# A change to a kernel

A Trainium2 kernel in Tile. Each change is traced through the code before it is run; then its result is given, and at the end why.

## The inputs

From the reference program:

~~~python
D_MODEL = 1024
BATCH = 1
SEQ = 512
DEPTH = 1
CHUNK = 64
CONV_CH = D_MODEL
CONV_WIDTH = 31
SG_WIDTH = D_MODEL
SG_HEADS = 8
SG_HEAD_DIM = SG_WIDTH // SG_HEADS
SG_BLOCK = 128
N_GROUPS = 4
EXPERTS_PER_GROUP = 8
N_EXPERTS = N_GROUPS * EXPERTS_PER_GROUP
TOP_K = 2
D_EXPERT = D_MODEL // 2
EXPERT_BLOCK = 256
IN_COLS = 2 * CONV_CH + 2 * SG_WIDTH + 2 * D_MODEL
EPS = 1e-6
DEPTH_2 = 2
N_META = 16
MIX_WIDTH = D_MODEL
ATTN_WIDTH = MIX_WIDTH // 2
CONV_WIDTH_2 = MIX_WIDTH - ATTN_WIDTH
HEAD_DIM = 64
N_Q_HEADS = ATTN_WIDTH // HEAD_DIM
N_KV_HEADS = 2
GROUP = N_Q_HEADS // N_KV_HEADS
KV_WIDTH = N_KV_HEADS * HEAD_DIM
CONV_GROUPS = 8
CONV_K = 3
WINDOW = 128
BLOCK = 128
LEAD_PAD = BLOCK - N_META
ROPE_THETA = 500000.0
ROT_DIM = HEAD_DIM // 4
D_FF = 4 * D_MODEL
IN_WIDTH = ATTN_WIDTH + 2 * KV_WIDTH + 3 * CONV_WIDTH_2
_drawn_inputs = setup_inputs
def setup_inputs(seed=0):
    out = dict(first_inputs(seed))
    for name, value in second_inputs(seed + 1).items():
        if name != "x":
            out[name + "_2"] = value
    return out
def setup_inputs(seed=0):
    import zlib
    import numpy as np
    out = dict(_drawn_inputs(seed))
    spreads = {}
    factors = {'sg_ln_g': 8.712,
     'b_sg': 18.482,
     'b_router_group': 50.854,
     'b_router_expert': 31.675,
     'sinks_2': 8.0,
     'conv_b': 3.312,
     'conv_ln_g': 5.864,
     'conv_ln_b': 6.898,
     'b_conv_out': 2.813,
     'sg_ln_b': 23.046,
     'b_sg_out': 3.339,
     'b_out': 3.79,
     'norm_ffn_g': 5.009}
    for name, (base, spread) in spreads.items():
        noise = np.random.default_rng([zlib.crc32(name.encode()), seed]).standard_normal(out[name].shape)
        drawn = base * np.exp(spread * noise) if base else spread * noise
        out[name] = __import__('jax').numpy.asarray(drawn.astype(out[name].dtype))
    for name, factor in factors.items():
        out[name] = (out[name] * factor).astype(out[name].dtype)
    return out
~~~

## The kernel

This version passes the check below. Parts that the changes do not touch are left out, as marked.

~~~python
from collections import deque
from contextlib import ExitStack
import numpy as np
import concourse.bacc as _bacc
import concourse.bass as bass
import concourse.tile as tile
from concourse import mybir
from concourse.bass import ds
from concourse.bass_utils import run_bass_kernel_spmd
F32 = mybir.dt.float32
F32R = mybir.dt.float32r
BF16 = mybir.dt.bfloat16
# ... lines 13 to 16 left out
PSUM = bass.MemoryType.PSUM
D = 1024
KC = 8
T = 512
NT = 4
EPS = 1e-6
TAPS = 31
UNIT = 1024
NE = 32
NSTAT = 2
NHEAVY = 6
KEY = 1024
class Cols:
    def __init__(self, spec):
        self.at, n = {}, 0
# ... lines 32 to 40 left out
CS = Cols([
    ("ident", 128), ("tri", 128), ("ii", 64), ("eye32", 32), ("iota64", 64), ("iota128", 128), ("iota32", 32),
    ("g4", 4), ("e8", 8), ("sort", 32), ("cap", 32), ("off", 1), ("pid", 1), ("p64", 1),
])
C2 = Cols([("pre", 8), ("post", 8), ("mpre", 8), ("mpost", 8), ("ag", 4), ("cg", 4), ("cw", 12)])
class Stream:
    def __init__(self, nc, raw, parts, ahead):
        self.nc, self.raw, self.parts, self.ahead = nc, raw, parts, ahead
        self.todo, self.ready, self.split = deque(), deque(), 0
    def plan(self, *sources):
        self.todo.extend((s, True) for s in sources)
    def plan_raw(self, *sources):
        self.todo.extend((s, False) for s in sources)
    def _emit(self):
        nc = self.nc
        src, cut = self.todo.popleft()
        src = src() if callable(src) else src
        w = self.raw.tile([128, UNIT], F32, tag="raw", name="raw")
        nc.sync.dma_start(w, src)
        if not cut:
            self.ready.append((w, None))
            return
        hi = self.parts.tile([128, UNIT], F32R, tag="whi", name="whi")
        lo = self.parts.tile([128, UNIT], F32R, tag="wlo", name="wlo")
        nc.scalar.activation(hi, w, AF.Copy)
        nc.vector.tensor_tensor(lo, w, hi.bitcast(F32), op=ALU.subtract)
        self.ready.append((hi, lo))
        self.split += 1
    def get(self, ahead=None):
        self.prefetch(1 + (self.ahead if ahead is None else ahead))
        u = self.ready.popleft()
        if u[1] is not None:
            self.split -= 1
        return u
    def prefetch(self, n):
        while (self.split < n or not self.ready) and self.todo:
            self._emit()
class Kernel:
    def __init__(self, tc, a, dbg=None):
        self.tc, self.nc, self.a, self.dbg = tc, tc.nc, a, dbg or {}
        self.bg = deque()
    def run_bg(self, n):
        while n > 0 and self.bg:
            n -= self.bg.popleft()()
    def split(self, hi, lo, src):
        self.nc.scalar.activation(hi, src, AF.Copy)
        self.nc.vector.tensor_tensor(lo, src, hi.bitcast(F32), op=ALU.subtract)
    def mm3(self, out, whi, wlo, xhi, xlo, first, last):
        mm = self.nc.tensor.matmul
        mm(out, whi, xhi, start=first, stop=False)
        mm(out, whi, xlo, start=False, stop=False)
        mm(out, wlo, xhi, start=False, stop=last)
    def dense(self, ps, x, w=None):
        hi, lo = w or self.ws.get()
        for k in range(KC):
            s = slice(k * 128, (k + 1) * 128)
            self.mm3(ps, hi[:, s], lo[:, s], x[k][0], x[k][1], k == 0, k == KC - 1)
    def mm3x(self, out, shi, slo, whi, wlo, first, last):
        mm = self.nc.tensor.matmul
        mm(out, shi, whi, start=first, stop=False)
        mm(out, shi, wlo, start=False, stop=False)
        mm(out, slo, whi, start=False, stop=last)
    def rstd_cols(self, ps, r, tiles, acc, mean):
        nc = self.nc
        for i, (o, n) in enumerate(tiles):
            nc.tensor.matmul(ps[:n, i:i + 1], acc[:, o:o + n], mean, start=True, stop=True)
        for s in self.runs(tiles):
            n = tiles[s.start][1]
            nc.scalar.activation(r[:n, s], ps[:n, s], AF.Sqrt, bias=self.eps[:n])
            nc.vector.reciprocal(r[:n, s], r[:n, s])
    @staticmethod
    def runs(tiles):
        s = 0
        while s < len(tiles):
            e = s
            while e < len(tiles) and tiles[e][1] == tiles[s][1]:
                e += 1
            yield slice(s, e)
            s = e
    def bcast(self, ps, r, diag, tiles):
        nc = self.nc
        for i, (o, n) in enumerate(tiles):
            nc.vector.tensor_scalar(diag[:n, o:o + n], self.ident[:n, :n], r[:n, i:i + 1], None, op0=ALU.mult)
        nc.tensor.matmul(ps, self.ones, diag, start=True, stop=True)
    def consts(self, pool):
# ... lines 126 to 128 left out
        self.ident = self.cst("ident")
# ... lines 130 to 138 left out
        nc.vector.tensor_copy(self.tri_b, self.cst("tri"))
        self.cp = pool
        self.c1 = pool.tile([128, C1.n], F32, name="c1")
        nc.scalar.dma_start(self.c1, a["c1"])
        self.c2t = pool.tile([128, 2, C2.n], F32, name="c2t")
    def cst(self, name, n=None):
        o, w = CS.at[name]
        return self.cs[:, o:o + (n or w)]
    def col(self, name, i):
        o, _ = C1.at[name]
# ... lines 149 to 155 stand in the diff
        nc, tc, a, ws = self.nc, self.tc, self.a, self.ws
        chunk, bank, aux = self.chunk, self.bank, self.bank
        with ExitStack() as es:
            rp = es.enter_context(tc.tile_pool(name="rp1", bufs=1, side="right", reuse_waits="tile"))
            def tmp(name, dt=F32):
                return rp.tile([128, T], dt, tag="tmp", bufs=4, name=name)
            def small(name):
                return rp.tile([128, NT], F32, tag="small", bufs=4, name=name)
            x = []
            for c in range(0, KC, 2):
                xc = chunk("x0"), chunk("x0")
# ... lines 167 to 170 left out
            for c in range(KC):
                if c == 0:
                    nc.scalar.activation(acc, x[c], AF.Square)
                else:
                    sq = tmp("sq")
                    nc.scalar.activation(sq, x[c], AF.Square)
                    nc.vector.tensor_tensor(acc, acc, sq, op=ALU.add)
# ... lines 178 to 182 left out
            for c in range(KC):
                n = tmp("xn")
                nc.vector.scalar_tensor_tensor(n, x[c], self.col("g_mix", c), pb, op0=ALU.mult, op1=ALU.mult)
                hl = chunk("xnh", F32R), chunk("xnl", F32R)
                self.split(*hl, n)
                xn.append(hl)
            rows = {}
            for i, n in enumerate(("b_v", "ln_g", "ln_b", "b_sg")):
                for h in range(2):
                    rows[n, h] = chunk("row")
                    nc.scalar.dma_start(rows[n, h], bass.AP(
                        tensor=a["rows"].tensor, offset=a["rows"].offset + i * D + h * T, ap=[[0, 128], [1, T]]))
            wst = rp.tile([128, 8, 128], F32, name="wst")
# ... lines 196 to 232 left out
            for h in range(2):
                pv = [bank("pv") for _ in range(NT)]
                for q in range(4):
                    hi, lo = ws.get()
                    for kk in range(2):
                        k, s = 2 * q + kk, slice(kk * 512, kk * 512 + 512)
                        for t in range(NT):
                            ts = slice(t * 128, t * 128 + 128)
                            xh, xl = xn[k][0][:, ts], xn[k][1][:, ts]
# ... lines 242 to 311 left out
            state = {}
# ... lines 313 to 316 left out
            def cn_sub(c):
# ... lines 318 to 321 left out
                else:
                    sq = tmp("sq")
# ... lines 324 to 364 left out
    def mixed(self, x1, mix, rp, rt):
# ... lines 366 to 383 left out
        for c in range(KC):
# ... lines 385 to 391 left out
            else:
                sq = self.chunk("sq")
# ... lines 394 to 398 left out
    def router(self, acc, tok, pl, rp):
        nc, a = self.nc, self.a
        V, tt = nc.vector, nc.vector.tensor_tensor
# ... lines 402 to 405 left out
        def first(name, vals, m, iota, n):
            e = new(name + "_e", NT, n)
            tt(e, vals, m[:, :, None].to_broadcast([128, NT, n]), op=ALU.is_equal)
            io = iota[:, None, :].to_broadcast([128, NT, n])
# ... lines 410 to 436 left out
        V.tensor_reduce(gm, gl, op=ALU.max, axis=AX.X)
# ... lines 438 to 445 left out
        V.tensor_reduce(v1, e8, op=ALU.max, axis=AX.X)
        o1 = first("e1", e8, v1, self.cst("e8"), 8)
        V.scalar_tensor_tensor(e8, o1, -3.0e38, e8, op0=ALU.mult, op1=ALU.add)
        V.tensor_reduce(v2, e8, op=ALU.max, axis=AX.X)
# ... lines 450 to 457 left out
        tt(Ab, A[0], A[1], op=ALU.add)
        tt(As, A[0], A[1], op=ALU.add)
# ... lines 460 to 470 left out
        self.rw = rw = keep("rw", NT, 64)
# ... lines 472 to 478 left out
        def weights():
# ... lines 480 to 485 left out
            gs = new("gs", NT)
# ... lines 487 to 493 left out
        def order():
            ck = new("ck", NE)
# ... lines 496 to 504 left out
            V.tensor_scalar(perm, self.cst("iota64"), pc, None, op0=ALU.is_equal)
        def order_pe():
            po = self.bank("po")
            nc.tensor.matmul(po[:, :NE], self.cst("pid")[:NE].to_broadcast([NE, 128]), perm[:NE, :NE],
                             start=True, stop=True)
# ... lines 510 to 516 left out
            nc.scalar.activation(rwT[:64], pq[:64], AF.Copy)
            self.rwT = rwT
        def placed():
            pp = self.bank("pp")
# ... lines 521 to 523 left out
            self.rwp = keep("rwp", NT, 64)
            nc.scalar.activation(self.rwp, pp[:, :256].rearrange("p (t e) -> p t e", e=64), AF.Copy)
        kd, self.key, self.keyb = [], [], []
        def keys():
            kc = new("kc", NT, NE)
            pk_ = new("pkey", NE)
            V.tensor_scalar(pk_, pos, float(KEY), None, op0=ALU.mult)
            tt(kc, cum, pk_[:, None, :].to_broadcast([128, NT, NE]), op=ALU.add)
# ... lines 532 to 536 left out
        def keys_rows(i):
            d, pb, kb = self.chunk("kd"), self.bank("pb"), self.chunk("keyb")
            self.bcast(pb, self.key[i], d, self.TT)
            nc.scalar.activation(kb, pb, AF.Copy)
            self.keyb.append(kb)
        def overs():
            cc = new("cc", 1)
            V.scalar_tensor_tensor(junk, cnt, 1.0, self.cst("eye32"), op0=ALU.mult, op1=ALU.mult, accum_out=cc)
            pn = self.bank("pn")
            nc.tensor.matmul(pn[:, :NE], cc[:NE].to_broadcast([NE, 128]), perm[:NE, :NE], start=True, stop=True)
            over, self.nov, self.oov = new("over", NE), keep("nov", NE), keep("oov", NE)
            tt(over, pn[:, :NE], self.cst("cap"), op=ALU.subtract)
            V.tensor_scalar(self.nov, over, 0.0, None, op0=ALU.is_gt)
            for i in range(1, 4):
                V.scalar_tensor_tensor(self.nov, over, float(128 * i), self.nov, op0=ALU.is_gt, op1=ALU.add)
            self.ntot = keep("ntot", 1, dt=I32)
            with nc.allow_low_precision(reason="a small count"):
                V.tensor_reduce(self.ntot, self.nov, op=ALU.add, axis=AX.X)
        def starts(i):
            g = gt[i].rearrange("p (a b) -> p a b", b=NE)
            tt(g, self.cst("iota32")[:, None, :].to_broadcast([128, 16, NE]),
               self.cst("iota32")[:, i * 16:i * 16 + 16, None].to_broadcast([128, 16, NE]), op=ALU.is_lt)
            tt(g, g, self.nov[:, None, :].to_broadcast([128, 16, NE]), op=ALU.mult)
            V.tensor_reduce(self.oov[:, i * 16:i * 16 + 16], g, op=ALU.add, axis=AX.X)
# ... lines 561 to 567 stand in the diff
            def get():
                if p < NSTAT:
                    return we[p, j]
                if p not in state:
# ... lines 572 to 628 stand in the diff
        for c in range(KC):
            self.gather(0, c)
            if c == 1:
                lower[1]()
# ... lines 633 to 721 stand in the diff
            last = len(batch) - 1
            for n, (ys, pt) in enumerate(batch):
                yh, yl = ys[c // 4]
                s = slice((c % 4) * 128, (c % 4) * 128 + 128)
# ... lines 726 to 765 stand in the diff
        tt, ts, stt = V.tensor_tensor, V.tensor_scalar, V.scalar_tensor_tensor
        ctr = rp.tile([128, 1], F32, name="ctr")
        V.memset(ctr, 0.0)
        n = nc.values_load(self.ntot[0:1, 0:1], min_val=0, max_val=NE + 16)
        with tc.For_i(0, n, 1):
            def new(name, *shape, dt=F32):
                return rp.tile([128] + list(shape), dt, name=name)
            d, m, kk = new("od", NE), new("om", NE), new("ok", NE)
            ts(d, self.oov, ctr, -1.0, op0=ALU.subtract, op1=ALU.mult)
            tt(m, self.nov, d, op=ALU.is_gt)
            stt(m, d, 0.0, m, op0=ALU.is_ge, op1=ALU.mult)
            stt(kk, self.cst("iota32"), float(KEY), self.cst("cap"), op0=ALU.mult, op1=ALU.add)
            stt(kk, d, 128.0, kk, op0=ALU.mult, op1=ALU.add)
            key, ef, ei = new("okey", 1), new("oef", 1), new("oei", 1, dt=I32)
            stt(kk, kk, 1.0, m, op0=ALU.mult, op1=ALU.mult, accum_out=key)
            stt(m, m, 1.0, self.eo, op0=ALU.mult, op1=ALU.mult, accum_out=ef)
            V.tensor_copy(ei, ef)
            ts(ctr, ctr, 1.0, None, op0=ALU.add)
            e = nc.sync.value_load(ei[0:1, 0:1], min_val=0, max_val=NE - 1)
            io = new("oio", 128)
            ts(io, self.cst("iota128"), key, None, op0=ALU.add)
            P, Pw, Pt = self.chunk("oP"), self.chunk("oPw"), self.chunk("oPt")
            for t in range(NT):
                s = slice(t * 128, t * 128 + 128)
                k0, k1 = (self.key[i][:, t:t + 1] for i in range(2))
                w0, w1 = (self.wts[i][:, t:t + 1] for i in range(2))
                ts(P[:, s], io, k0, None, op0=ALU.is_equal)
                stt(P[:, s], io, k1, P[:, s], op0=ALU.is_equal, op1=ALU.add)
                ts(Pw[:, s], io, k0, w0, op0=ALU.is_equal, op1=ALU.mult)
                ts(Pt[:, s], io, k1, w1, op0=ALU.is_equal, op1=ALU.mult)
            tt(Pw, Pw, Pt, op=ALU.add)
            pw = self.bank("pw")
            for t in range(NT):
                mm(pw[:, 0:1], Pw[:, t * 128:t * 128 + 128], self.ones[:, 0:1], start=t == 0, stop=t == NT - 1)
            wc = new("owc", 1)
            V.tensor_copy(wc, pw[:, 0:1])
            xs = []
            for q in range(2):
                p = self.bank("pg")
                for j in range(4):
                    o = p[:, j * 128:j * 128 + 128]
                    for t in range(NT):
                        for i, src in enumerate((self.hh, self.hl)):
# ... lines 809 to 832 left out
            py = [self.bank("y0"), self.bank("y1")]
# ... lines 834 to 836 left out
            base = new("obase", 1)
            ts(base, self.cst("pid"), key, None, op0=ALU.add)
            PT = self.chunk("oPT")
            ts(PT, self.keyb[0], base, None, op0=ALU.is_equal)
            stt(PT, self.keyb[1], base, PT, op0=ALU.is_equal, op1=ALU.add)
            ys = [self.chunk("oy") for _ in range(2)]
# ... lines 843 to 848 left out
    NM = 16
    N2 = 528
    MID = 272
    T2 = ([(0, 16), (16, 128), (144, 128)], [(272, 128), (400, 128)])
    def chunk2(self, name, dt=F32):
        return self.c2.tile([128, self.N2], dt, tag="c2", bufs=42, name=name)
    def pair(self, name):
        return self.p2.tile([128, 2, 512], F32, tag="mm", bufs=3, name=name)
# ... lines 857 to 869 left out
    def products(self, units, outs, x, hook=None, order=range(KC)):
        mm = self.nc.tensor.matmul
# ... lines 872 to 884 left out
    def dense2(self, x, meta=True, hook=None):
        u, ps = self.ws.get(), self.pair("p")
        self.products([u], [self.parts(ps, meta)], x, hook)
        return self.whole(ps, meta)
    def leave(self, x, meta, evac, chain):
        us, ps = [self.ws.get() for _ in range(3)], [self.pair("p") for _ in range(3)]
        for hf in range(2):
            cols = self.half(meta, hf)
            w = cols.stop - cols.start
            for i in range(3):
# ... lines 895 to 897 left out
                self.products([us[i]], [[(ps[i][:, hf, :w], cols)]], x, hook)
                evac(i, hf, ps[i][:, hf, :w], cols)
                if hf and i == 0:
                    self.ws.prefetch(3)
    def enter(self, x, meta, chain, prep, evac, order=range(KC)):
        us, ps = [self.ws.get(2 - i) for i in range(3)], [self.pair("p") for _ in range(3)]
        for hf in range(2):
            cols = self.half(meta, hf)
            w = cols.stop - cols.start
            def hook(n):
# ... lines 908 to 912 left out
                if hf == 1 and n == 4:
                    self.ws.prefetch(1)
            self.products(us, [[(p[:, hf, :w], cols)] for p in ps], x, hook, order)
            for i in range(3):
                evac(i, hf, ps[i][:, hf, :w], cols)
        self.ws.prefetch(2)
    class Chain:
        def __init__(self, k, mean, meta, cols=None):
            self.k, self.mean, self.meta, self.cols = k, mean, meta, cols
            self.acc = [k.c2.tile([128, k.MID], F32, tag="acc", bufs=4, name="acc") for _ in range(2)]
            self.started = [False] * 2
            self.pb, self.d = [None] * 2, [None] * 2
        def view(self, hf):
            c = self.k.half(self.meta, hf)
            o = hf * self.k.MID
            return self.acc[hf][:, c.start - o:c.stop - o]
        def add(self, hf, src):
            nc, k = self.k.nc, self.k
            v = self.view(hf)
            if not self.started[hf]:
# ... lines 933 to 939 stand in the diff
        def stats(self, hf):
            k, nc = self.k, self.k.nc
            tiles = k.tiles2(self.meta, hf)
            n = len(tiles)
            pr, r = k.b2("pr"), k.c2.tile([128, 4], F32, tag="r", bufs=6, name="r")
            for i, (o, _) in enumerate(tiles):
                o -= hf * k.MID
                nc.tensor.matmul(pr[:, i:i + 1], self.acc[hf][:, o:o + 128], self.mean, start=True, stop=True)
            if self.cols:
# ... lines 949 to 957 left out
        def diag(self, hf, r, tiles):
            k, nc = self.k, self.k.nc
            self.d[hf] = d = k.c2.tile([128, k.MID], F32, tag="d", bufs=2, name="d")
            for i, (o, n) in enumerate(tiles):
                o -= hf * k.MID
                nc.vector.tensor_scalar(d[:n, o:o + n], k.ident[:n, :n], r[:n, i:i + 1], None, op0=ALU.mult)
        def spread(self, hf):
# ... lines 965 to 967 left out
            w = k.half(True, hf).stop - hf * k.MID
# ... lines 969 to 972 left out
            self.pb[hf] = pb[:, c.start - hf * k.MID:c.stop - hf * k.MID]
        def powers(self):
            k, nc = self.k, self.k.nc
            out = []
            for hf in range(2):
# ... lines 978 to 980 left out
                t = [k.c2.tile([128, 4], F32, tag="pw", bufs=4, name="pw") for _ in range(2)]
                for i, (o, _) in enumerate(tiles):
# ... lines 983 to 989 left out
    def col2(self, l, name, i):
        o, _ = C2.at[name]
        return self.c2t[:, l, o + i:o + i + 1]
    def scaled(self, hl, h, gain, cols):
        hi, lo = hl
# ... lines 995 to 999 left out
    def block2(self, h, out):
        nc, a = self.nc, self.a
        V = nc.vector
        tt, ts, stt = V.tensor_tensor, V.tensor_scalar, V.scalar_tensor_tensor
        act = nc.scalar.activation
        NM, N2 = self.NM, self.N2
# ... lines 1006 to 1020 left out
        of, op = C1.at["g_fin"][0], C2.at["pre"][0]
# ... lines 1022 to 1045 left out
        us, ps = [self.ws.get(2 - i) for i in range(3)], [self.pair("p") for _ in range(3)]
        self.products(us, [self.parts(p, True) for p in ps], aa, first)
        squares(KC - 1)
        early = []
        for p in ps:
            v, view = self.whole(p, True)
# ... lines 1052 to 1078 left out
        for l in range(2):
            last = l == 1
            meta = not last
            col = lambda n, i: self.col2(l, n, i)
            state = {}
# ... lines 1084 to 1099 left out
            later = deque()
# ... lines 1101 to 1106 left out
            def rope(raw, meta):
# ... lines 1108 to 1112 left out
                p, view = self.whole(pr, meta)
# ... lines 1114 to 1193 left out
            def tile(t):
                u = Tile()
                u.nq, u.q0 = 128, NM + t * 128
                u.k0 = 0 if t == 0 else u.q0 - 128
                u.ncol = 144 if t == 0 else 256
                u.m0 = 256 - u.ncol
                own = vtok[:, t * 128:t * 128 + 128]
                if t == 0:
                    u.blocks = [(0, NM, vmeta), (NM, 128, own)]
                else:
                    u.blocks = [(0, 128, vtok[:, t * 128 - 128:t * 128]), (128, 128, own)]
                return u
# ... lines 1206 to 1211 left out
            ca, ys = Chain(m512, meta), [None] * KC
# ... lines 1213 to 1215 left out
            def attn_out(hf, i):
                if hf == 0:
                    ys[i] = self.hl2("y")
                c = self.half(meta, hf)
                f = yA[:, i, c]
                stt(f, f, col("ag", i), ca.pb[hf], op0=ALU.mult, op1=ALU.mult)
                self.split(ys[i][0][:, c], ys[i][1][:, c], f)
# ... lines 1223 to 1243 left out
            cc, yB = [], []
            for i in range(3, 15):
                for w in work.get(i, ()):
                    w()
                hooks = {4: [lambda: ca.spread(0), lambda: attn_outs(0), lambda: attn_sum(1)]} if i == 14 else {}
                p, view = self.dense2(aa, meta if i < 6 or i == 14 else True, lambda n: [f() for f in hooks.get(n, ())])
                if i < 6:
                    raws[i - 2] = self.chunk2("e")
                    act(view(raws[i - 2]), p, AF.Copy)
                    if i == 3:
                        raws[0] = early[2]
                elif i < 10:
                    cc.append(self.chunk2("cc"))
                    act(view(cc[-1]), p, AF.Copy)
# ... lines 1258 to 1271 stand in the diff
                    tt(view(g), p, view(state["R"]), op=ALU.mult)
                    tt(view(yB[0]), view(yB[0]), view(g), op=ALU.mult)
                if later:
                    later.popleft()()
            while later:
                later.popleft()()
            cb = Chain(m512, meta)
# ... lines 1279 to 1285 stand in the diff
                if hf == 0 and i == 0:
                    ca.stats(1)
                if hf == 0 and i == 1:
                    ca.spread(1)
                    attn_outs(1)
            self.leave(aa, meta, gated, cb)
            def conv_out(hf, n):
                i = n - 4
                if i >= 0:
                    if hf == 0:
                        ys[n] = self.hl2("y")
                    c = self.half(meta, hf)
                    f = yB[i][:, c]
                    stt(f, f, col("cg", i), cb.pb[hf], op0=ALU.mult, op1=ALU.mult)
                    self.split(ys[n][0][:, c], ys[n][1][:, c], f)
            post, oo = Chain(mean, meta), [None] * KC
            def projected(i, hf, p, c):
                if hf == 0:
                    oo[i] = self.chunk2("o")
                act(oo[i][:, c], p, AF.Copy)
                post.add(hf, oo[i][:, c])
            self.enter(ys, meta, cb, conv_out, projected)
            for i in (3, 4):
                p, view = self.dense2(ys, meta)
                oo[i] = self.chunk2("o")
                act(view(oo[i]), p, AF.Copy)
                for hf in range(2):
                    post.add(hf, oo[i][:, self.half(meta, hf)])
            self.leave(ys, meta, lambda i, *v: projected(i + 5, *v), post)
            am = [None] * KC
            def added(o, chain, gain, hf, c, dst, pre):
                cols = self.half(meta, hf)
                stt(o[c][:, cols], o[c][:, cols], col(gain, c), chain.pb[hf], op0=ALU.mult, op1=ALU.mult)
                tt(h[c][:, cols], h[c][:, cols], o[c][:, cols], op=ALU.add)
                if dst is not None:
                    if hf == 0:
                        dst[c] = self.hl2("a")
                    self.scaled(dst[c], h[c], pre(c), cols)
            sq, hid, ff = Chain(mean, meta), [], []
# ... lines 1325 to 1331 stand in the diff
            pw = None
            for qt in range(4):
                if qt == 0:
                    self.enter(am, meta, post, lambda hf, n: added(oo, post, "post", hf, n, am, lambda c: col("mpre", c)),
                               rectified)
                else:
                    hid = []
                for c in range(len(hid), KC):
                    p, view = self.dense2(am, meta)
                    t, hl = self.chunk2("t"), self.hl2("h")
                    act(view(t), p, AF.Relu)
                    tt(view(t), view(t), view(t), op=ALU.mult)
                    cols = self.cols2(meta)
                    self.split(hl[0][:, cols], hl[1][:, cols], t[:, cols])
                    hid.append(hl)
                for c in range(KC if qt < 3 else 5):
                    p, view = self.dense2(hid, meta)
                    if qt == 0:
                        ff.append(self.chunk2("ff"))
                        act(view(ff[c]), p, AF.Copy)
                    else:
                        tt(view(ff[c]), view(ff[c]), p, op=ALU.add)
                    if qt == 1:
                        for hf in range(2):
                            sq.add(hf, h[c][:, self.half(meta, hf)])
                    if qt == 2 and c == 0:
                        pw = sq.powers()
                        fin = Chain(mean, meta, pw)
# ... lines 1360 to 1401 left out
    on = (d < 16)[:, None]
# ... lines 1403 to 1425 left out
def pack(i):
    f = lambda n: np.asarray(i[n], dtype=np.float32)
    w_in, b_in = f("w_in")[0], f("b_in")[0]
    blocks = [w_in[:, j * D:(j + 1) * D] for j in range(6)]
# ... lines 1430 to 1445 left out
    o["w1"] = np.concatenate([
        units_dense(interleave(blocks[1], blocks[0])),
        units_rows(blocks[3], 512),
        units_dense(blocks[2]),
        units_dense(interleave(blocks[5], f("w_sg_out")[0])),
        units_dense(blocks[4]), units_dense(f("w_conv_out")[0]), units_dense(f("w_out")[0]),
# ... lines 1452 to 1462 left out
    o["metaT"] = f("meta_tokens_2").T.reshape(KC, 128, 16)
    o["sinks"] = f("sinks_2")[:, HEADS]
    c2, w2 = [], []
    for l in range(2):
        v = {
            "pre": cols(f("mix_pre_g_2")[l]), "post": cols(f("mix_post_g_2")[l]), "mpre": cols(f("mlp_pre_g_2")[l]),
            "mpost": cols(f("mlp_post_g_2")[l]), "ag": cols(f("attn_out_g_2")[l][heads]), "cg": cols(f("conv_out_g_2")[l]),
            "cw": f("conv_w_2")[l].reshape(3, 4, 128).transpose(2, 0, 1).reshape(128, 12),
        }
        c2.append(np.concatenate([v[n] for n in C2.at], axis=1))
        w = f("w_in_2")[l]
        wq, wk, wv, wb, wc, wh = np.split(w, [512, 640, 768, 1280, 1792], axis=1)
        w2.append(units_dense(np.concatenate([wk, wv, wq[:, heads], wc, wh, wb], axis=1)))
        wo = f("w_out_2")[l]
        w2.append(units_dense(np.concatenate([wo[:512][heads], wo[512:]], axis=0)))
        up, dn = f("w_up_2")[l], f("w_down_2")[l]
        for qt in range(4):
            w2.append(units_dense(up[:, qt * D:(qt + 1) * D]))
            w2.append(units_dense(dn[qt * D:(qt + 1) * D]))
    o["c2"], o["w2"] = np.stack(c2, axis=1), np.concatenate(w2)
    return {k: np.ascontiguousarray(v) for k, v in o.items()}
def body(tc, a):
    nc = tc.nc
# ... lines 1486 to 1499 stand in the diff
        for c in range(KC):
            nc.gpsimd.dma_start(h[c][:, :Kernel.NM], a["metaT"][c])
        nc.gpsimd.dma_start(k.c2t, a["c2"])
        with ExitStack() as e1:
            k.ck = e1.enter_context(tc.tile_pool(name="ck", bufs=1))
            k.ps = e1.enter_context(tc.tile_pool(name="ps", bufs=1, space=PSUM))
            mix = k.block1(x2)
            with tc.tile_pool(name="rs", bufs=1, side="right", reuse_waits="tile") as rs:
                with tc.tile_pool(name="rt", bufs=1, side="right", reuse_waits="tile") as rt:
                    acc, tok, pl = k.mixed(x2, mix, rs, rt)
                    lower, rest = k.router(acc, tok, pl, rs)
                    k.first_tokens(lower)
                with tc.tile_pool(name="rp", bufs=1, side="right", reuse_waits="tile") as rp:
                    k.experts(x2, rp, rest)
                with tc.tile_pool(name="ro", bufs=1, side="right", reuse_waits="tile") as ro:
                    k.overflow(x2, ro)
        k.c2 = es.enter_context(tc.tile_pool(name="c2", bufs=1, reuse_waits="tile"))
        k.p2 = es.enter_context(tc.tile_pool(name="p2", bufs=1, space=PSUM, reuse_waits="tile"))
        k.block2(h, a["out"])
def kernel(**inputs):
    arrays = pack(inputs)
    nc = _bacc.Bacc("TRN2", target_bir_lowering=False, num_devices=1)
    a = {n: nc.dram_tensor(f"in_{n}", v.shape, F32, kind="ExternalInput").ap() for n, v in arrays.items()}
    a["out"] = nc.dram_tensor("out_0", [KC, 128, T], F32, kind="ExternalOutput").ap()
    with tile.TileContext(nc) as tc:
        body(tc, a)
    r = run_bass_kernel_spmd(nc, [{f"in_{n}": v for n, v in arrays.items()}], core_ids=[0])
    return np.ascontiguousarray(r.results[0]["out_0"].reshape(D, T).T)[None]
~~~

## The check

Each version is built for the chip and then run in the instruction-level simulator with its race detector on. The run must end, and the outputs must be finite and agree with the reference within bounds. A version can fail by a data race, a semaphore race, a deadlock, NaN or inf, wrong values, a read of memory that it has not written, or a refusal by the build. The simulator fills memory that was never written with NaN and refuses most reads of bytes that still belong to an earlier tile. Tile gives a tile its slot at its first write; tiles of one tag take their slots in the order in which the code first writes them, while other ready work may be reordered; a deadlock over slots is found when the kernel is built. The race detector takes semaphore waits and drains, with what follows from them, as order. Queue order serves between TensorE's matmuls and transposes, except in the row-tile case below; on another engine it does not order a compute instruction's write after an earlier compute instruction's read, whatever the distance. It also counts as data races, when nothing orders them, two engines on one PSUM bank and 32-partition quadrant, reads included; two matmuls from different row tiles of one tiling mode into one bank and quadrant; and two Pool instructions in which different Q7 cores both read or both write the same 16 partitions, the cores being counted from each operand's start partition. A wait on an engine's compute instruction covers its earlier compute instructions. Most reads of SBUF or PSUM bytes last written under another tensor's name are refused, padding included.

## Change 1, to the kernel above

~~~diff
--- before.py
+++ after.py
@@ -149,7 +149,7 @@
         return self.c1[:, o + i:o + i + 1]
     TT = [(i * 128, 128) for i in range(NT)]
     def chunk(self, name, dt=F32):
-        return self.ck.tile([128, T], dt, tag="ck", bufs=43, name=name)
+        return self.ck.tile([128, T], dt, tag="ck", bufs=39, name=name)
     def bank(self, name, shape=(128, T)):
         return self.ps.tile(list(shape), F32, tag="bank", bufs=8, name=name)
     def block1(self, x1):
@@ -561,7 +561,30 @@
         return ((lambda: lower(0), lambda: lower(1)),
                 [weights, order, order_pe, placed, keys, lambda: keys_rows(0), lambda: keys_rows(1), overs,
                  lambda: starts(0), lambda: starts(1)])
-    def expert_units(self, order):
+    @staticmethod
+    def places():
+        heavies = [[p] for p in range(NSTAT, NSTAT + NHEAVY)]
+        lights = [[p, p + 1] for p in range(NSTAT + NHEAVY, NE, 2)]
+        groups, n = [[list(range(NSTAT))]], 0
+        while heavies or lights:
+            if heavies and (n % 3 < 2 or not lights):
+                groups.append([heavies.pop(0)] + ([lights.pop(0)] if lights else []))
+            else:
+                groups.append([lights.pop(0) for _ in range(min(2, len(lights)))])
+            n += 1
+        return groups
+    @staticmethod
+    def steps(groups):
+        out, due = [], None
+        for g, blocks in enumerate(groups):
+            for b, ps in enumerate(blocks):
+                for q in range(len(ps)):
+                    out.append(("gu", g, b, q))
+                    if due and q == 0:
+                        out.append(due)
+                due = ("down", g, b, 0)
+        return out + [due]
+    def expert_units(self):
         we, nc = self.a["we"], self.nc
         state = {}
         def src(p, j):
@@ -572,57 +595,43 @@
                     state[p] = nc.sync.value_load(self.eoi[0:1, p:p + 1], min_val=0, max_val=NE - 1)
                 return we[ds(state[p], 1), j].rearrange("o p n -> (o p) n")
             return get
-        for i, p in enumerate(order):
-            self.ws.plan(*[src(p, j) for j in range(8)])
-            if i:
-                self.ws.plan_raw(*[src(order[i - 1], j) for j in range(8, 12)])
-        self.ws.plan_raw(*[src(order[-1], j) for j in range(8, 12)])
-    @staticmethod
-    def places():
-        heavy = lambda p: NSTAT <= p < NSTAT + NHEAVY
-        lights = list(range(NSTAT + NHEAVY, NE))
-        heavies = list(range(NSTAT, NSTAT + NHEAVY))
-        groups = [list(range(NSTAT))]
-        while lights or heavies:
-            if heavies:
-                groups.append(heavies[:2])
-                heavies = heavies[2:]
-            for _ in range(2 if heavies else 99):
-                if lights:
-                    groups.append(lights[:4])
-                    lights = lights[4:]
-        return groups, heavy
-    def group(self, g):
-        ps = self.groups[g]
-        return (128 if self.heavy(ps[0]) else 64), len(ps), ps[0], self.rwp if g else self.rw
+        groups = self.groups = self.places()
+        for kind, g, b, q in self.steps(groups):
+            if kind == "gu":
+                self.ws.plan(*[src(groups[g][b][q], j) for j in range(8)])
+            else:
+                self.ws.plan_raw(*[src(p, 8 + j) for j in range(4) for p in groups[g][b]])
     def setup(self, g):
-        m, n, p0, table = self.group(g)
-        io = self.cst("iota128" if m == 128 else "iota64")
+        blocks, table = self.groups[g], self.rwp if g else self.rw
+        nb = len(blocks)
         P = []
         for i in range(2):
-            pt = self.chunk("P", F32R)[:, :2 * n * m].rearrange("p (t q j) -> p t q j", t=2, q=n)
-            self.nc.vector.tensor_tensor(pt, io[:, None, None, :].to_broadcast([128, 2, n, m]),
-                                         table[:, 2 * i:2 * i + 2, p0:p0 + n, None].to_broadcast([128, 2, n, m]),
-                                         op=ALU.is_equal)
+            pt = self.chunk("P", F32R)[:, :2 * nb * 128].rearrange("p (t n) -> p t n", t=2)
+            for b, ps in enumerate(blocks):
+                n = len(ps)
+                m = 128 // n
+                io = self.cst("iota128", m)
+                self.nc.vector.tensor_tensor(
+                    pt[:, :, b * 128:b * 128 + 128].rearrange("p t (q j) -> p t q j", q=n),
+                    io[:, None, None, :].to_broadcast([128, 2, n, m]),
+                    table[:, 2 * i:2 * i + 2, ps[0]:ps[0] + n, None].to_broadcast([128, 2, n, m]), op=ALU.is_equal)
             P += [pt[:, 0], pt[:, 1]]
-        self.xg[g] = [[self.chunk("xg", F32R) for _ in range(4)] for _ in range((n * m + 127) // 128)]
+        self.xg[g] = [[self.chunk("xg", F32R) for _ in range(4)] for _ in blocks]
         self.onehot[g] = P
     def gather(self, g, c):
-        m, n, _, _ = self.group(g)
-        P = self.onehot[g]
+        blocks, P = self.groups[g], self.onehot[g]
+        n = 128 * len(blocks)
         pg = self.bank("pg")
         for s, src in enumerate((self.hh, self.hl)):
             for t in range(NT):
-                self.nc.tensor.matmul(pg[:, s * n * m:(s + 1) * n * m],
-                                      src[t][c // 4][:, (c % 4) * 128:(c % 4) * 128 + 128],
-                                      P[t].rearrange("p q j -> p (q j)"), start=t == 0, stop=t == NT - 1)
-        e = 128 // m
-        for i, xt in enumerate(self.xg[g]):
-            dst = xt[c // 2].rearrange("p (c q s j) -> p c q s j", c=2, s=2, j=m)[:, c % 2]
-            srcv = pg[:, :2 * n * m].rearrange("p (s q j) -> p q s j", s=2, j=m)[:, i * e:(i + 1) * e]
-            self.nc.scalar.activation(dst, srcv, AF.Copy)
+                self.nc.tensor.matmul(pg[:, s * n:s * n + n], src[t][c // 4][:, (c % 4) * 128:(c % 4) * 128 + 128],
+                                      P[t], start=t == 0, stop=t == NT - 1)
+        for b, ps in enumerate(blocks):
+            q = len(ps)
+            dst = self.xg[g][b][c // 2].rearrange("p (c q s j) -> p c q s j", c=2, q=q, s=2)[:, c % 2]
+            view = pg[:, :2 * n].rearrange("p (s b q j) -> p b q s j", s=2, b=len(blocks), q=q)[:, b]
+            self.nc.scalar.activation(dst, view, AF.Copy)
     def first_tokens(self, lower):
-        self.groups, self.heavy = self.places()
         self.xg, self.onehot = {}, {}
         self.setup(0)
         lower[0]()
@@ -633,89 +642,82 @@
     def experts(self, x1, rp, rest):
         nc, ws = self.nc, self.ws
         V, mm = nc.vector, nc.tensor.matmul
-        groups, heavy, xg, onehot = self.groups, self.heavy, self.xg, self.onehot
-        setup, gather, width = self.setup, self.gather, lambda g: self.group(g)[:2]
-        items = [(p, g, q) for g, ps in enumerate(groups) for q, p in enumerate(ps)]
-        n_items = len(items)
-        wsl = {}
+        groups, xg, onehot = self.groups, self.xg, self.onehot
+        wsl, hs, made = {}, {}, {}
         def setup_weights(g):
-            m, n, _, table = self.group(g)
-            e = 128 // m
+            table = self.rwp if g else self.rw
             pw = self.bank("pw")
-            for q, p in enumerate(groups[g]):
-                o = (q % e) * m
-                for t in range(NT):
-                    mm(pw[o:o + m, q // e:q // e + 1], onehot[g][t][:, q].bitcast(F32),
-                       table[:, t, NE + p:NE + p + 1], start=t == 0, stop=t == NT - 1)
+            for b, ps in enumerate(groups[g]):
+                m = 128 // len(ps)
+                for q, p in enumerate(ps):
+                    for t in range(NT):
+                        mm(pw[q * m:q * m + m, b:b + 1], onehot[g][t][:, b * 128 + q * m:b * 128 + q * m + m].bitcast(F32),
+                           table[:, t, NE + p:NE + p + 1], start=t == 0, stop=t == NT - 1)
             wsl[g] = rp.tile([128, 2], F32, tag="wsl", bufs=4, name="wsl")
-            V.tensor_copy(wsl[g][:, :n // e], pw[:, :n // e])
-        def stationary(i, c):
-            p, g, q = items[i]
-            if heavy(p):
-                v = xg[g][q][c // 2].rearrange("p (c s j) -> p c s j", c=2, s=2)[:, c % 2]
-                return v[:, 0], v[:, 1]
-            v = xg[g][q // 2][c // 2].rearrange("p (c q j) -> p c q j", c=2, q=2)[:, c % 2, q % 2]
-            return v, None
-        def gu(i, fill):
+            V.tensor_copy(wsl[g][:, :len(groups[g])], pw[:, :len(groups[g])])
+        def gu(g, b, q, fill):
             pg, pu = self.bank("gate"), self.bank("up")
+            light = len(groups[g][b]) == 2
             for j in range(8):
                 hi, lo = ws.get()
                 po = (pg, pu)[j % 2]
                 for kk in range(2):
                     c = 2 * (j // 2) + kk
-                    xh, xl = stationary(i, c)
-                    s = slice(kk * 512, kk * 512 + 512)
+                    xt, s = xg[g][b][c // 2], slice(kk * 512, kk * 512 + 512)
+                    if light:
+                        xh = xt[:, kk * 256 + q * 128:kk * 256 + q * 128 + 128]
+                    else:
+                        xh, xl = xt[:, kk * 256:kk * 256 + 128], xt[:, kk * 256 + 128:kk * 256 + 256]
                     mm(po, xh, hi[:, s], start=c == 0, stop=False)
-                    mm(po, xh, lo[:, s], start=False, stop=c == KC - 1 and xl is None)
-                    if xl is not None:
+                    mm(po, xh, lo[:, s], start=False, stop=c == KC - 1 and light)
+                    if not light:
                         mm(po, xl, hi[:, s], start=False, stop=c == KC - 1)
                 fill(j)
             gs, us = self.chunk("gs"), self.chunk("us")
             nc.scalar.activation(gs, pg, AF.Copy)
             V.tensor_copy(us, pu)
             return gs, us
-        def hidden(i, gs, us):
-            m = 128 if heavy(items[i][0]) else 64
-            eye = self.ident if m == 128 else self.cst("ii")
-            if m == 64:
-                b = self.bank("gT")
-                pt = [b[:, :256], b[:, 256:]]
+        def hidden(g, b, q, gs, us):
+            light = len(groups[g][b]) == 2
+            m, eye = (64, self.cst("ii")) if light else (128, self.ident)
+            if light:
+                t = self.bank("gT")
+                pt = [t[:, :256], t[:, 256:]]
             else:
                 pt = [self.bank("gT"), self.bank("uT")]
             for src, dst in zip((gs, us), pt):
                 for f in range(4):
                     mm(dst[:, f * m:(f + 1) * m], src[:, f * 128:(f + 1) * 128], eye, start=True, stop=True)
-            hs = self.chunk("hs")[:, :4 * m]
-            nc.scalar.activation(hs, pt[0], AF.Silu)
-            V.tensor_tensor(hs, hs, pt[1], op=ALU.mult)
-            return hs
-        state = {}
-        def down(i, hs):
-            p, g, q = items[i]
-            m, _ = width(g)
-            o = 0 if m == 128 else (q % 2) * 64
-            if o == 0:
-                state["y"] = [self.bank("y0"), self.bank("y1")]
-            py = state["y"]
+            h = hs[g, b, q] = self.chunk("hs")[:, :4 * m]
+            nc.scalar.activation(h, pt[0], AF.Silu)
+            V.tensor_tensor(h, h, pt[1], op=ALU.mult)
+        def to_tokens(g, b):
+            ps = groups[g][b]
+            base = rp.tile([128, 1], F32, tag="base", bufs=2, name="base")
+            V.tensor_scalar(base, self.cst("pid" if len(ps) == 1 else "p64"), float(ps[0] * KEY), None, op0=ALU.add)
+            pt = self.chunk("PT", F32R)
+            V.tensor_scalar(pt, self.keyb[0], base, None, op0=ALU.is_equal)
+            V.scalar_tensor_tensor(pt, self.keyb[1], base, pt.bitcast(F32), op0=ALU.is_equal, op1=ALU.add)
+            return pt
+        def down(g, b):
+            n = len(groups[g][b])
+            m = 128 // n
+            pt = to_tokens(g, b)
+            py = [self.bank("y0"), self.bank("y1")]
             for k in range(4):
-                w, _ = ws.get()
+                w = [ws.get()[0] for _ in range(n)]
                 for h in range(2):
-                    mm(py[h][o:o + m], hs[:, k * m:(k + 1) * m], w[:, h * 512:h * 512 + 512], start=k == 0, stop=k == 3)
-            if m == 64 and o == 0:
-                return None
-            wc = wsl[g][:, (q if m == 128 else q // 2):][:, :1]
-            ys = []
+                    for q in range(n):
+                        i = (h + q) % 2
+                        mm(py[i][q * m:q * m + m], hs[g, b, q][:, k * m:k * m + m], w[q][:, i * 512:i * 512 + 512],
+                           start=k == 0, stop=k == 3)
+            ys, wc = [], wsl[g][:, b:b + 1]
             for h in range(2):
                 yh = rp.tile([128, T], F32R, tag="y", bufs=12, name="yh")
                 yl = rp.tile([128, T], F32R, tag="y", bufs=12, name="yl")
                 nc.scalar.activation(yh, py[h], AF.Copy, scale=wc)
                 V.scalar_tensor_tensor(yl, py[h], wc, yh.bitcast(F32), op0=ALU.mult, op1=ALU.subtract)
                 ys.append((yh, yl))
-            base = rp.tile([128, 1], F32, tag="base", bufs=2, name="base")
-            V.tensor_scalar(base, self.cst("pid" if m == 128 else "p64"), float((p - o // 64) * KEY), None, op0=ALU.add)
-            pt = self.chunk("PT", F32R)
-            V.tensor_scalar(pt, self.keyb[0], base, None, op0=ALU.is_equal)
-            V.scalar_tensor_tensor(pt, self.keyb[1], base, pt.bitcast(F32), op0=ALU.is_equal, op1=ALU.add)
             return ys, pt
         def combine(batch, c):
             pc = self.bank("pc")
@@ -726,40 +728,50 @@
                 mm(pc, yh[:, s], pt, start=n == 0, stop=False)
                 mm(pc, yl[:, s], pt, start=False, stop=n == last)
             V.tensor_tensor(x1[c], x1[c], pc, op=ALU.add)
+        def later(batch):
+            pieces.extend([lambda c=c: combine(batch, c) for c in range(KC)])
+        def drain(n):
+            for _ in range(min(n, len(pieces))):
+                pieces.popleft()()
         pieces, rest = deque(), deque(rest)
-        hs, batch = None, []
-        for i in range(n_items):
-            p, g, q = items[i]
-            if i:
-                if q == 0 and g + 1 < len(groups) or i == 1:
-                    setup(g + 1)
+        batch, prev = [], None
+        steps = self.steps(groups)
+        n_gu = 0
+        for i, (kind, g, b, q) in enumerate(steps):
+            if kind == "down":
+                final = i == len(steps) - 1
+                if final:
+                    later(batch)
+                    batch = []
+                    drain(len(pieces) - 5)
+                    hidden(*prev)
+                    drain(len(pieces) - 3)
+                batch.append(down(g, b))
+                if len(batch) == 2 or final:
+                    later(batch)
+                    batch = []
+                if final:
+                    drain(10 ** 6)
+                continue
+            if n_gu == 1 or n_gu > 1 and b == q == 0:
+                if g + 1 < len(groups):
+                    self.setup(g + 1)
                     pieces.appendleft(lambda g=g: setup_weights(g + 1))
-                    pieces.extendleft([lambda g=g, c=c: gather(g + 1, c) for c in reversed(range(KC))])
-                left = 8 * (len(groups[g]) - q)
-            if i == 1:
-                rest.appendleft(lambda: setup_weights(0))
-            def fill(j, i=i):
-                if i < 2 and rest:
+                    pieces.extendleft([lambda g=g, c=c: self.gather(g + 1, c) for c in reversed(range(KC))])
+                if n_gu == 1:
+                    rest.appendleft(lambda: setup_weights(0))
+            left = 8 * (sum(len(ps) for ps in groups[g][b:]) - q)
+            def fill(j):
+                if j == 1 and prev:
+                    hidden(*prev)
+                if n_gu < 2 and rest:
                     rest.popleft()()
-                    if i == 0 and rest:
+                    if n_gu == 0 and rest:
                         rest.popleft()()
-                if i and pieces:
-                    for _ in range(-(-len(pieces) // max(left - j, 1))):
-                        pieces.popleft()()
-            gs, us = gu(i, fill)
-            if i:
-                y = down(i - 1, hs)
-                if y:
-                    batch.append(y)
-                if len(batch) == 2:
-                    pieces.extend([lambda b=batch, c=c: combine(b, c) for c in range(KC)])
-                    batch = []
-            hs = hidden(i, gs, us)
-        y = down(n_items - 1, hs)
-        while pieces:
-            pieces.popleft()()
-        for c in range(KC):
-            combine(batch + [y], c)
+                if n_gu and pieces:
+                    drain(-(-len(pieces) // max(left - j, 1)))
+            prev = (g, b, q) + gu(g, b, q, fill)
+            n_gu += 1
     def overflow(self, x1, rp):
         nc, tc = self.nc, self.tc
         V, mm = nc.vector, nc.tensor.matmul
@@ -933,7 +945,7 @@
                 self.started[hf] = True
                 nc.scalar.activation(v, src, AF.Square)
                 return
-            sq = k.c2.tile([128, k.MID], F32, tag="sq", bufs=3, name="sq")
+            sq = k.c2.tile([128, k.MID], F32, tag="sq", bufs=2, name="sq")
             s = sq[:, :v.shape[-1]]
             nc.scalar.activation(s, src, AF.Square)
             nc.vector.tensor_tensor(v, v, s, op=ALU.add)
@@ -1258,14 +1270,12 @@
                 elif i < 14:
                     c = i - 10
                     tt(view(cc[c]), p, view(cc[c]), op=ALU.mult)
-                    u = self.c2.tile([128, N2 + 2], F32, tag="u", bufs=2, name="u")
-                    V.memset(u[:, :2], 0.0)
-                    tt(u[:, 2:], cc[c], state["rr"], op=ALU.mult)
+                    u, y = cc[c], self.chunk2("yB")
                     cc[c] = None
-                    y = self.chunk2("yB")
-                    ts(y, u[:, 0:N2], col("cw", c), None, op0=ALU.mult)
+                    tt(u, u, state["rr"], op=ALU.mult)
+                    ts(y, u, col("cw", 8 + c), None, op0=ALU.mult)
                     for j in (1, 2):
-                        stt(y, u[:, j:j + N2], col("cw", 4 * j + c), y, op0=ALU.mult, op1=ALU.add)
+                        stt(y[:, j:], u[:, :N2 - j], col("cw", 8 - 4 * j + c), y[:, j:], op0=ALU.mult, op1=ALU.add)
                     yB.append(y)
                 else:
                     g = self.chunk2("bg")
@@ -1279,7 +1289,7 @@
             for hf in range(2):
                 cb.add(hf, yB[0][:, self.half(meta, hf)])
             def gated(i, hf, p, c):
-                g = self.c2.tile([128, self.MID], F32, tag="sq", bufs=3, name="bg")[:, :c.stop - c.start]
+                g = self.c2.tile([128, self.MID], F32, tag="sq", bufs=2, name="bg")[:, :c.stop - c.start]
                 tt(g, p, state["R"][:, c], op=ALU.mult)
                 tt(yB[i + 1][:, c], yB[i + 1][:, c], g, op=ALU.mult)
                 cb.add(hf, yB[i + 1][:, c])
@@ -1325,7 +1335,7 @@
             def rectified(i, hf, p, c):
                 if hf == 0:
                     hid.append(self.hl2("h"))
-                t = self.c2.tile([128, self.MID], F32, tag="sq", bufs=3, name="t")[:, :c.stop - c.start]
+                t = self.c2.tile([128, self.MID], F32, tag="sq", bufs=2, name="t")[:, :c.stop - c.start]
                 act(t, p, AF.Relu)
                 tt(t, t, t, op=ALU.mult)
                 self.split(hid[i][0][:, c], hid[i][1][:, c], t)
@@ -1486,14 +1496,13 @@
     with ExitStack() as es:
         k = Kernel(tc, a)
         cp = es.enter_context(tc.tile_pool(name="cp", bufs=1))
-        raw = es.enter_context(tc.tile_pool(name="raw", bufs=6))
+        raw = es.enter_context(tc.tile_pool(name="raw", bufs=8))
         parts = es.enter_context(tc.tile_pool(name="parts", bufs=5))
         es.enter_context(tc.manual_schedule())
         k.consts(cp)
         k.ws = Stream(nc, raw, parts, 2)
         k.ws.plan(*[a["w1"][i] for i in range(a["w1"].shape[0])])
-        groups, _ = k.places()
-        k.expert_units([p for g in groups for p in g])
+        k.expert_units()
         k.ws.plan(*[a["w2"][i] for i in range(a["w2"].shape[0])])
         h = [cp.tile([128, Kernel.N2], F32, tag=f"h{c}", name=f"h{c}") for c in range(KC)]
         x2 = [t[:, Kernel.NM:] for t in h]
~~~

### Trace

1. The diff, in order.
- `chunk`: tag "ck" goes from 43 to 39 slots of 2 KiB.
- `places`, `steps`: groups become lists of blocks; a block is one heavy place or two light ones. `steps` orders "gu" and "down".
- `expert_units`: plans weight units in `steps` order. A light block's down is 8 raw units.
- `setup`, `gather`: one-hots, xg layout, bank "pg".
- `first_tokens`: no longer sets `groups`.
- `experts`: `setup_weights`, `gu`, `hidden`, `to_tokens`, `down` (banks y0, y1) and the driving loop.
- `Chain.add`, `gated`, `rectified`: tag "sq" goes from 3 to 2 slots.
- Convolution: tile "u" goes, shifted writes into y instead.
- `body`: raw goes from 6 to 8 slots of 4 KiB.

2. Space. During block 1, raw grows by 8 KiB and ck shrinks by 4 × 2 KiB = 8 KiB, so the net is zero. In block 2, raw adds 8192 bytes. The removed u (2 × 530 × 4 = 4240, with padding 4288) and one sq (1088) give back 5376. Growth is about 2.8 KiB, and the full total cannot be formed from the printed lines.

3. `places` by hand: heavies [2]..[7], lights [8,9]..[30,31]. Groups are [[0,1]], [[2],[8,9]], [[3],[10,11]], [[12,13],[14,15]], and so on, and the last (index 9) is [[28,29],[30,31]]. `steps` begins gu(0,0,0), gu(0,0,1), gu(1,0,0), down(0,0), gu(1,1,0), down(1,0), gu(1,1,1). It ends gu(9,1,0), down(9,0), gu(9,1,1), down(9,1). `self.groups` is set in `expert_units`, called in `body` before `first_tokens`.

4. `setup` and `gather`. With nb=2, pt is [128, 2, 256] and fills the 512-column chunk. For a light block, `cst("iota128", m)` takes the first 64 columns; the heavy and light places already share one table of ranks. The gather writes pg columns 0:256, then 256:512. The second start clears bits, not data, after the first sum is complete. Source "(s b q j)" indexed at b and destination "(c q s j)" indexed at c%2 both give p q s j. These agree.

5. `gu` reads kk·256 + q·128, 128 columns, for a light block: hi and lo side by side. A heavy block takes hi at kk·256 and lo 128 later. Both match the layout. `hidden` folds hi and lo through "ii" as before, and its vector read of the shared bank waits for the scalar write of h.

6. `down`: does crossing i=(h+q)%2 break accumulation? For k=0 the pairs (i,q) are (0,0), (1,1), (1,0), (0,1), each started once. q=0 covers quadrants 0 and 1, q=1 covers 2 and 3. The Trainium skill's PSUM page makes zero regions bank × quadrant, and these are column tiles with full K. The sums stay separate.

7. `to_tokens`: the old light base used (p − o//64)·KEY with p the second place, which is ps[0]·KEY. The new value is the same.

8. Stream order. `plan_raw(... for j in range(4) for p in groups[g][b])` yields j outer, p inner. `w = [ws.get()[0] for _ in range(n)]` inside `for k in range(4)` takes them the same way. The order agrees. How many raw slots does it take?

9. `get` calls `prefetch(1 + 2)`, which emits while `self.split < 3`. After get j=5 of a gu, units 6 and 7 are split, so split=2. At get j=6 the stream must emit until one more cut unit, N0, is ready, and a down lies between. For a light block that is 8 raw units. Each keeps its slot until the down matmuls have read it. They fill all 8 slots of `raw`. N0 is the ninth tile: its DMA on SP waits for one of the eight. The old code had 4 raw units plus N0, which is 5 of 6.

10. What waits behind N0? `_emit` then places `nc.scalar.activation(hi, w, AF.Copy)` and the vector subtract in their queues at get j=6. Under `tc.manual_schedule()` these stay where the code puts them. ScalarE and VectorE are strict FIFO by the Trainium skill's TensorE page. So both engines stop at N0 until a down matmul frees a raw slot.

11. A middle trip: down(0,0) after gu(1,0,0). Its hs came from `hidden` at j==1, before N0. fill(6) and fill(7) each issue one piece (9 pieces, left 24). Banks held are gate, up, two pieces, y0 and y1: 6 of 8. The PE can therefore reach the k=0 matmuls, which free raw0 and raw1, provided the builder lets SP's tile wait for a reader later in the code. This trip closes under that reading; under strict program-order slot allocation it would already stick.

12. The last trip: gu(9,1,1), then down(9,1). The queue after the last gu holds 8 raw units for places 30 and 31, then w2's first unit, planned after `k.expert_units()`. At get j=6 the eight raws take all slots and w2's unit 0 is N0. The scalar queue holds act(N0), then `nc.scalar.activation(gs, pg, AF.Copy)`. The final branch calls `hidden(*prev)`, which needs gs and writes hs[9,1,1].

13. What frees a raw slot there? raw0 (q=0, k=0) is read by (h=0,q=0) and (h=1,q=0). Between them on PE stands (h=0,q=1), which reads hs[9,1,1]. MATMULs go in program order. The cycle is: DMA N0 → last reader of raw0 → hs[9,1,1] → gs → act(N0) → DMA N0. Even earlier, hidden's PE products wait on gs and stand before every down matmul. No raw tile can be released, because the previous down(9,0) used its own set, all freed and already retaken.

14. Remaining places. The convolution with y[:, j:] += u[:, :N2−j]·cw reverses the tap index (8+c, 4+c, c), the same as the old u[j:] with two zero columns. `sq` with 2 slots: each tile is read soon after its write, with the readers behind it in code, so it rotates. `wsl` has 4 slots for groups at most one ahead.

15. Weighing. Values, banks and layouts trace clean. The raw pool is one slot short of eight held units plus the next cut one. In middle trips that may resolve, but at the final down it closes a cycle through the scalar queue whatever the timing. The forecast is a deadlock over slots, found by the build.

Verdict before the run: it deadlocks (chance of passing: 10 in 100).

### Result

The version deadlocked.

~~~text
DeadlockException: Deadlock detected!
Tile raw_9348 (needed by I-9349, InstDMACopy from kernel.py::59) is waiting for a slot of tag 'raw' (without tag= or offset=, a tile's tag is its name) of pool 'raw' (bufs=8); all of that tag's slots are held by raw_9332, raw_9334, raw_9336, raw_9338, raw_9340, raw_9342, raw_9344, raw_9346.
If the tiles on a line above must be live at the same time, raise bufs= for their tag or give some of them another tag.
  line 1533, in kernel: with tile.TileContext(nc) as tc:
~~~

## Trying a fix

Steps 9 to 13 found it: raw_9332 to raw_9346 fill `bufs=8`; raw_9348 is the ninth, likely w2's unit. `prefetch` must stop at seven unread raw units. Separately, 19 downs pair off into nine batches, so the final `later(batch)` is empty and `combine` reads an unwritten `pc`.

~~~diff
--- before.py
+++ after.py
@@ -74,5 +74,5 @@
         return u
     def prefetch(self, n):
-        while (self.split < n or not self.ready) and self.todo:
+        while (self.split < n and len(self.ready) - self.split < 7 or not self.ready) and self.todo:
             self._emit()
 class Kernel:
@@ -730,5 +730,5 @@
             V.tensor_tensor(x1[c], x1[c], pc, op=ALU.add)
         def later(batch):
-            pieces.extend([lambda c=c: combine(batch, c) for c in range(KC)])
+            pieces.extend([lambda c=c: combine(batch, c) for c in range(KC) if batch])
         def drain(n):
             for _ in range(min(n, len(pieces))):
~~~

The eighth raw unit is now emitted inside `down`, and the next cut unit only after the k=0 matmuls, so its slot depends on readers already placed, behind `hidden`. Unit order and pool sizes stay. An empty batch adds nothing to `x1`. Heavy downs hold four raw units and are untouched. The remaining risk is the 39 `ck` slots, where the deadlock may have hidden trouble. A pass is likelier than not. Chance of passing: 77 in 100.

The patched version passed the check.

The run confirms that both hunks together pass the check; neither was tested alone, and the patched version was not run on a chip. The cap cures the deadlock. It gives up reading the next cut unit ahead before a light `down`; expert order and crossed matmuls stay. "`prefetch` must stop at seven" is too strong: a lower cap also leaves room, and a ninth `raw` slot is another place, its 4 KiB uncounted.

## Why change 1 failed

The rule comes from the code and the message: a slot returns only after its tile's readers, so with the pool full a tile that waits for a slot needs at least one held tile whose readers depend, by data or by queue order, on nothing that waits for one of those slots. By its get j=6 the old last `gu` had also drawn 4 + 4 uncut units and a cut one, nine tiles for 6 slots. It was protected by `down(i - 1, hs)`, whose hs was already made and which stood before `hidden(i, gs, us)`, so its matmuls could free slots.

The second fault has its own rule: a batch that no `down` filled must queue no `combine`, since then no matmul writes `pc` before `V.tensor_tensor(x1[c], x1[c], pc, op=ALU.add)` reads it.

On a chip. The build stops while the instructions are being ordered, so no program exists and nothing reaches a chip.

The trace in hindsight. Steps 8 to 10, 12 and 13 decided it; their count for the new code and their closed path hold.

Step 15 is false in "Values, banks and layouts trace clean": `later(batch)` runs once with an empty batch, which queues eight reads of an unwritten `pc`. No step ran the pairing over the 1 + 6 + 12 = 19 blocks.

Step 9 is false where it gives the old code 5 of 6 without exception: the old last `gu` met nine tiles. Step 11's escape for the middle trip rested on a guess about slot allocation. The numbers in the message point to the last trip: `raw_9348` follows `raw_9346` with room for one DMA only, while in a middle trip the next place's first unit would call `nc.sync.value_load` in between. The old last trip, which passed, also shows that a tile may wait for a reader later in the code.

Step 2 left the space total open; the patched version has the same pool sizes, so it fits. It also keeps the crossed `down` loop, the shifted convolution and two `sq` slots, and passes the check with them.

To carry over. When a change enlarges a burst of prefetched tiles, count the burst plus the next tile against the pool, and see whether that tile's consumer stands, in its engine's queue, ahead of something that the work freeing the burst needs, above all at the last trip. Where results are paired into batches, count them and run the final flush with an empty batch.
